# A change to a kernel

A Trainium2 kernel in raw Bass. Each change is traced through the code before it is run; then its result is given, and at the end why.

## The inputs

From the reference program:

~~~python
D_MODEL = 1024
BATCH = 1
SEQ = 512
DEPTH = 1
DEC_BATCH = 8
DEC_SEQ = 1
PAST_LEN = 1024
PAGE_SIZE = 128
SSD_EXPAND = 2
D_INNER = SSD_EXPAND * D_MODEL
SSD_HEAD_DIM = 64
SSD_HEADS = D_INNER // SSD_HEAD_DIM
SSD_GROUPS = 4
SSD_STATE = 128
CONV_W = 4
CONV_DIM = D_INNER + 2 * SSD_GROUPS * SSD_STATE
SSD_CHUNK = 128
DT_MIN = 0.001
DT_MAX = 0.1
N_HEADS = 16
N_KV_HEADS = 4
HEAD_DIM = 64
ATTN_WIDTH = N_HEADS * HEAD_DIM
KV_WIDTH = N_KV_HEADS * HEAD_DIM
IDX_HEADS = 8
IDX_DIM = 64
IDX_SCALE = (IDX_HEADS ** -0.5) * (IDX_DIM ** -0.5)
TOPK_MAX = 256
ROPE_THETA = 10000.0
Q_BLOCK = 128
D_FF = ((8 * D_MODEL // 3 + 255) // 256) * 256
EPS = 1e-6
IN_SIZES = (D_INNER, CONV_DIM, SSD_HEADS, ATTN_WIDTH, KV_WIDTH, KV_WIDTH,
            IDX_HEADS * IDX_DIM, IDX_DIM, IDX_HEADS, D_MODEL, D_MODEL)
N_IN = sum(IN_SIZES)
kernel_name = "hybrid_ssd_dsa_gated_decoder_step"
~~~

The reference program's inputs, by name, type and shape:

~~~text
x_prompt: float32 [1, 512, 1024]
x_sample: float32 [8, 1, 1024]
cache_k: float32 [1, 80, 128, 4, 64]
cache_v: float32 [1, 80, 128, 4, 64]
cache_idx_k: float32 [1, 80, 128, 64]
state_ssm: float32 [1, 8, 32, 64, 128]
state_conv: float32 [1, 8, 3, 3072]
page_table: int32 [8, 8]
g_mix_pre: float32 [1, 1024]
w_in: float32 [1, 1024, 9320]
g_idx_k: float32 [1, 64]
b_idx_k: float32 [1, 64]
conv_w: float32 [1, 4, 3072]
conv_b: float32 [1, 3072]
dt_bias: float32 [1, 32]
a_log: float32 [1, 32]
d_skip: float32 [1, 32]
g_ssd: float32 [1, 2048]
w_ssd_out: float32 [1, 2048, 1024]
w_attn_out: float32 [1, 1024, 1024]
w_o: float32 [1, 1024, 1024]
g_mix_post: float32 [1, 1024]
g_ffn_pre: float32 [1, 1024]
w_gate_up: float32 [1, 1024, 5632]
w_down: float32 [1, 2816, 1024]
g_ffn_post: float32 [1, 1024]
~~~

## The kernel

This version passes the check below. Parts that the changes do not touch are left out, as marked.

~~~python
from contextlib import ExitStack
import concourse.bass as bass
import numpy as np
from concourse import mybir
F32 = mybir.dt.float32
F32R = mybir.dt.float32r
I32 = mybir.dt.int32
ALU = mybir.AluOpType
ACT = mybir.ActivationFunctionType
AX_X = mybir.AxisListType.X
P = 128
D = 1024
TP = 512
NS = 8
T = TP + NS
HB = T // 2
NBLK = TP // P
KD = D // P
PAST, PAGE = 1024, 128
NPG = PAST // PAGE
DI = 2 * D
HS, HDS, GS, NST = 32, 64, 4, 128
RH = HS // GS
CW = 4
CD = DI + 2 * GS * NST
NX = DI // P
NC = CD // P
NH, NKV, HD = 16, 4, 64
AW, KW = NH * HD, NKV * HD
NQ = AW // P
IH, IDM = 8, 64
NI = IH * IDM // P
# ... lines 33 to 36 left out
DFF = ((8 * D // 3 + 255) // 256) * 256
NF = DFF // P
EPS = 1e-6
NEG = -1.0e30
GONE = -3.0e38
C_Z = 0
C_XBC = DI
C_DT = C_XBC + CD
C_Q = C_DT + HS
C_K = C_Q + AW
C_V = C_K + KW
C_QI = C_V + KW
C_KI = C_QI + IH * IDM
C_GA = C_KI + IDM + IH
C_GB = C_GA + D
NMISC = IDM + IH + HS
U_T, U_Q, U_X, U_Z, U_G = 0, 5, 5 + NI + NQ, 5 + NI + NQ + NC, 5 + NI + NQ + NC + NX
U_SO = U_G + 2 * KD
U_AO = U_SO + 2 * KD
U_WO = U_AO + KD
U_GU = U_WO + KD
# ... lines 58 to 60 left out
O_T = KD
# ... lines 62 to 65 left out
O_SO = O_G + 2 * KD
O_AO = O_SO + KD
O_WO = O_AO + KD
O_GU = O_WO + KD
O_DN = O_GU + 2 * NF
L_Y, L_A, L_M, L_F, L_AH = KD, KD + NX, KD + NX + NQ, 2 * KD + NX + NQ, 3 * KD + NX + NQ
N_Y, N_F = KD, KD + NX
Q_O, Q_X, Q_D = KD, 2 * KD, 3 * KD
DN_K = (8, 8, NF - 16)
K_ID, K_ONE, K_UT, K_ROT, K_CAUS = 0, P, 2 * P, 3 * P, 4 * P
# ... lines 76 to 81 left out
K_END = K_DGN + NS
# ... lines 83 to 101 left out
        rows = cos[b * P:(b + 1) * P] if b < 4 else cos[TP:]
        c[:len(rows), K_COSK + 32 * b:K_COSK + 32 * (b + 1)] = rows
        rows = sin[b * P:(b + 1) * P] if b < 4 else sin[TP:]
# ... lines 105 to 109 left out
class Core:
    def __init__(self, nc, ctx):
        base = nc.sbuf_base + (-nc.sbuf_base) % 64
        def at(name, shape, offset, dtype=F32):
            return nc.alloc_sbuf_tensor_at(name, [P] + shape, dtype, offset=base + offset)
# ... lines 115 to 117 left out
        self.cst = at("cst", [K_END], 24576)
        offset = 24576 + 4 * K_END
        def small(name, cols):
            nonlocal offset
            t = at(name, [cols], offset)
            offset += 4 * cols + (-4 * cols) % 32
            return t
        self.prm = small("prm", 168)
        self.bcp = small("bcp", 224)
        self.rst = small("rst", T)
# ... lines 128 to 134 left out
        self.neg_a = small("neg_a", HS)
        self.dcol = small("dcol", NX)
# ... lines 137 to 146 left out
        self.xds = small("xds", NX * NS)
# ... lines 148 to 152 left out
        self.eps = small("eps", 1)
        self.zero = small("zero", 1)
        self.mx = small("mx", 8)
        self.nb = small("nb", 8)
# ... lines 157 to 174 stand in the diff
        self.xtoks = at("xtoks", [D], r2 + 16384)
        self.sq = at("sq", [2, T], r2 + 20480)
# ... lines 177 to 186 stand in the diff
        self.vtok = at("vtok", [5, KW], r5 + 10400)
        self.misc = at("misc", [5, NMISC], r5 + 15520)
# ... lines 189 to 192 left out
        self.csr = at("csr", [CD], r8)
        self.ktok = at("ktok", [5, KW], r8)
# ... lines 195 to 211 left out
        self.pt = at("pt", [4, TP], r8 + 21504)
        self.eqs = at("eqs", [9 * P], r8)
# ... lines 214 to 221 stand in the diff
        self.cbm = at("cbm", [P], r5 + 8320)
        self.btok = at("btok", [P], r5 + 8832)
# ... lines 224 to 226 left out
        self.xdt = at("xdt", [512], r8 + 16512)
# ... lines 228 to 241 left out
        self.yah = at("yah", [NQ, T], r3, F32R)
        self.yal = at("yal", [NQ, T], r4 + 8320, F32R)
        self.mh = at("mh", [KD, T], r8, F32R)
        self.ml = at("ml", [KD, T], r8 + 16640, F32R)
# ... lines 246 to 250 left out
        self.fh = at("fh", [KD, T], r8, F32R)
        self.fl = at("fl", [KD, T], r8 + 16640, F32R)
        self.ah = at("ah", [NF, T], r1, F32R)
        self.al = at("al", [NF, T], r1 + 45760, F32R)
        self.gs = at("gs", [T], r5 + 8320)
# ... lines 256 to 262 stand in the diff
        def sem(name):
            return ctx.enter_context(nc.semaphore(name))
        self.acc_made = sem("acc_made")
        self.av_done = sem("av_done")
        self.bcb_in = sem("bcb_in")
        self.blank_made = sem("blank_made")
# ... lines 269 to 276 left out
        self.const_in = sem("const_in")
# ... lines 278 to 286 left out
        self.dve_step = sem("dve_step")
        self.ea_made = sem("ea_made")
        self.eps_made = sem("eps_made")
# ... lines 290 to 300 left out
        self.hd_made = sem("hd_made")
        self.hi_half_made = sem("hi_half_made")
        self.hi_made = sem("hi_made")
        self.hn_made = sem("hn_made")
        self.hst_copied = sem("hst_copied")
# ... lines 306 to 311 stand in the diff
        self.kdup_made = sem("kdup_made")
        self.ki_made = sem("ki_made")
# ... lines 314 to 318 left out
        self.kv_made = sem("kv_made")
# ... lines 320 to 325 left out
        self.lo_half_made = sem("lo_half_made")
# ... lines 327 to 332 left out
        self.out_done = sem("out_done")
# ... lines 334 to 336 left out
        self.prm_copied = sem("prm_copied")
# ... lines 338 to 345 stand in the diff
        self.qsm_made = sem("qsm_made")
# ... lines 347 to 357 left out
        self.sh_made = sem("sh_made")
        self.smask_made = sem("smask_made")
        self.split_done = sem("split_done")
        self.sq_ready = sem("sq_ready")
        self.ss_done = sem("ss_done")
        self.state_in = sem("state_in")
        self.state_out = sem("state_out")
        self.std_made = sem("std_made")
# ... lines 366 to 379 left out
        self.unit_done = sem("unit_done")
# ... lines 381 to 389 left out
        self.wid_made = sem("wid_made")
# ... lines 391 to 396 stand in the diff
        self.y_made = sem("y_made")
        self.yas_made = sem("yas_made")
        self.yd_done = sem("yd_done")
        self.yo_copied = sem("yo_copied")
        self.yo_done = sem("yo_done")
        self.yo_out = sem("yo_out")
        self.yot_done = sem("yot_done")
# ... lines 404 to 415 left out
def program(nc, io):
    with ExitStack() as ctx:
        k, s = Core(nc, ctx), Sems(nc, ctx)
        raw_in, psum_free = (s.raw_in0, s.raw_in1), (s.psum_free0, s.psum_free1)
        page_in, state_in, cb_in = (s.page_in0, s.page_in1), (s.hst_in0, s.hst_in1), (s.cb_in0, s.cb_in1)
        tail_out, g_in = (s.tail_out0, s.tail_out1), (s.g_in0, s.g_in1, s.g_in2, s.g_in3)
        v_in = (s.v_in0, s.v_in1, s.v_in2, s.v_in3, s.v_in4)
        ps, ST, YHT, YL, KP, VP = k.ps, k.ST, k.YHT, k.YL, k.KP, k.VP
        cache_k, cache_v = (io[n].rearrange("l n t g d -> l n t (g d)") for n in ("cache_k", "cache_v"))
        ident = k.cst[:, K_ID:K_ID + P]
        ones = k.cst[:, K_ONE:K_ONE + P]
        rot = k.cst[:, K_ROT:K_ROT + P]
        w_in = io["w_in"][0].rearrange("(k p) n -> p k n", p=P)
        def dram(name, shape):
            return nc.dram_tensor(name, shape, F32, kind="Internal").ap()
# ... lines 431 to 441 left out
        def halves(ap):
            return ap.rearrange("p (a n) -> p a n", a=2)
        def two_banks(bank):
            return ps[:, bank:bank + 2, :].rearrange("p a n -> p (a n)")[:, 0:T]
        page_table = k.pages[0:1, :].bitcast(I32)
        def load_pages(eng, b, dst, cache, sem, parts=(0, 1)):
            for part in parts:
                first, last = part * NPG // 2, cache.shape[1] - 1
                page = [eng.value_load(page_table[0:1, b * NPG + first + j:b * NPG + first + j + 1], min_val=0, max_val=last) for j in range(NPG // 2)]
                for j in range(NPG // 2):
                    eng.dma_start(dst[:, first + j, :], cache[0, bass.ds(page[j], 1)].rearrange("o t d -> t (o d)")).then_inc(sem, 16)
# ... lines 453 to 461 left out
        def _(sp):
            def load(slot, src, cols=P, first=0, nk=KD):
                sp.dma_start(k.raw[:, slot, 0:nk, first:first + cols], src).then_inc(raw_in[slot], 16)
            def unit(u, src, **kw):
                if u >= 2:
                    sp.wait_ge(s.split_done, u - 1)
                load(u % 2, src, **kw)
# ... lines 469 to 471 left out
            def unit_source(u):
# ... lines 473 to 479 left out
                first, u0 = (C_GA, U_G) if u >= U_G else (C_Z, U_Z)
# ... lines 481 to 487 stand in the diff
                (96, 0, io["conv_b"][0].rearrange("(m c) -> m c", c=P)),
                (120, 0, io["g_mix_pre"][0].rearrange("(m c) -> m c", c=P)),
# ... lines 490 to 493 left out
            ):
                sp.dma_start(pr[row:row + src.shape[0], slot, :], src).then_inc(s.const_in, 16)
            for col, n, src in ((0, HS, io["dt_bias"]), (32, HS, io["a_log"]), (64, HS, io["d_skip"]),
# ... lines 497 to 505 stand in the diff
            sp.dma_start(page_table, io["page_table"].rearrange("b g -> (b g)").unsqueeze(0)).then_inc(s.state_in, 16)
            unit(2, w_in[:, :, C_K + P:C_K + 2 * P])
            unit(3, w_in[:, :, C_V:C_V + P])
            sp.dma_start(io["conv_sample"][0, :, 0:CW - 2, :], io["state_conv"][0, :, 1:CW - 1, :]).then_inc(s.out_done, 16)
            for m in (KD - 2, KD - 1):
# ... lines 511 to 522 stand in the diff
                sp.dma_start(io["k_prompt"][0, 0, b * P:(b + 1) * P], kk[:, b]).then_inc(s.out_done, 16)
            sp.dma_start(io["k_sample"][0, :, 0], kk[0:NS, 4]).then_inc(s.out_done, 16)
# ... lines 525 to 528 left out
            sp.dma_start(io["idx_k_prompt"][0, 0].rearrange("(b p) d -> p b d", p=P), k.kln[:, 0:NBLK, 0, :]).then_inc(s.out_done, 16)
            sp.dma_start(io["idx_k_sample"][0, :, 0], k.kln[0:NS, 4, 0, :]).then_inc(s.out_done, 16)
# ... lines 531 to 542 stand in the diff
            sp.dma_start(d_dd, k.wid[0:NS, :]).then_inc(s.bounce_out, 16)
# ... lines 544 to 664 left out
            with sp.Fori(0, KD // 2) as i:
                for j in range(6):
                    k0, nk = sum(DN_K[:j % 3]), DN_K[j % 3]
# ... lines 668 to 674 stand in the diff
                else:
                    sp.dma_start(io["y_sample"][:, 0, cols], k.yout[0:NS, n, :]).then_inc(s.yo_out, 16)
# ... lines 677 to 679 left out
        def _(pool):
            pool.memset(k.zero[:], 0.0).then_inc(s.zero_made, 1)
            pool.wait_ge(s.zero_made, 1)
            def split(slot, arrived, made, used, cols=P, nk=KD):
                pool.wait_ge(raw_in[slot], arrived)
                if used is not None:
                    pool.wait_ge(s.unit_done, used)
                raw, hi, lo = (t[:, slot, 0:nk, 0:cols] for t in (k.raw, k.wh, k.wl))
                pool.tensor_tensor(hi, raw, k.zero[:].unsqueeze(1).to_broadcast([P, nk, cols]), ALU.add).then_inc(s.hi_made, 1)
                pool.wait_ge(s.hi_made, made)
                pool.tensor_tensor(lo, raw, hi.bitcast(F32), ALU.subtract).then_inc(s.split_done, 1)
            def arrived(u):
                return 16 * (u // 2 + 1 + (u % 2 == 0))
            for u in range(5):
                split(u % 2, arrived(u), u + 1, u - 1 if u >= 2 else None, cols=P if u else NMISC)
            def units(u0, n):
                with pool.Fori(0, n // 2) as i:
                    for j in range(2):
                        u = u0 + j
                        split(u % 2, arrived(u) + 16 * i, u + 1 + 2 * i, u - 1 + 2 * i)
# ... lines 700 to 706 stand in the diff
            with pool.Fori(0, KD // 2) as i:
                for j in range(6):
                    u = U_DN + j
                    split(u % 2, arrived(u) + 48 * i, u + 1 + 6 * i, u - 1 + 6 * i, nk=DN_K[j % 3])
        @block.tensor
# ... lines 712 to 740 stand in the diff
                    mm = pe.matmul(ps[:, 5 + h, 0:HB], ones, src[:, m % 2, h * HB:(h + 1) * HB], start=(m == 0), stop=(m == KD - 1))
                mm.then_inc(s.ss_done, 1)
            for m in range(KD):
                if m >= 2:
                    free(m)
                for b in range(NBLK):
                    pe.transpose(ps[:, 2 * (m % 2), b * P:(b + 1) * P], k.xtok[:, b, m * P:(m + 1) * P], ident)
                pe.transpose(ps[:, 2 * (m % 2) + 1, 0:NS], k.xtoks[0:NS, m * P:(m + 1) * P], ident[0:NS, 0:NS]).then_inc(s.xt_done, 1)
# ... lines 749 to 754 stand in the diff
                if u >= 2:
                    pe.wait_ge(s.kv_made, u - 1)
                a = 4 + 2 * (u % 2)
# ... lines 758 to 769 stand in the diff
                pe.wait_ge(psum_free[(O_Q + j) % 2], (O_Q + j) // 2 + i)
                pe.wait_ge(s.split_done, U_Q + j + 1 + 2 * i)
# ... lines 772 to 792 left out
            for g in range(NKV + 1):
                if g >= 2:
                    pe.wait_ge(s.kt_copied, g - 1)
                for b in range(5):
                    rows, bank = (P, 4 + 2 * (g % 2)) if b < 4 else (NS, 5 + 2 * (g % 2))
                    src = (k.kdup[0:rows, b, g] if g < NKV else k.kln[0:rows, b]).rearrange("p c d -> p (c d)")
                    tr = pe.transpose(ps[:, bank, b % 4 * P:b % 4 * P + rows], src, ident[0:rows, 0:rows])
                tr.then_inc(s.kt_done, 1)
            pe.wait_ge(s.kt_copied, NKV + 1)
# ... lines 802 to 812 stand in the diff
                    mm = pe.matmul(ps[:, 6, (b * NPG + 2 * q) * IH:(b * NPG + 2 * q + 2) * IH], k.kit[:, b % 2, q, :], qsi[:, b, :], start=True, stop=True)
# ... lines 814 to 828 left out
            for qb in range(1, NBLK):
                for h in range(IH):
                    if n >= 4:
                        pe.wait_ge(s.rel_made, n - 3)
                    f = 64 * (h % 2)
# ... lines 834 to 841 stand in the diff
                        unit((u0 + j) % 2, o0 + j, xh, xl).then_inc(s.unit_done, 1)
            projections(U_X, O_X, NC, h_hi, h_lo)
            for g in range(NC // 4):
# ... lines 845 to 849 left out
                for q in range(4):
                    tr = pe.transpose(ps[0:CW - 1 + NS, 4 + g % 2, q * P:(q + 1) * P], k.tail[:, 4 * g + q, :], ident)
                tr.then_inc(s.tail_done, 1)
            pe.wait_ge(s.conv_made, NC)
            for g in range(2 * GS):
                tr = pe.transpose(ps[0:NS, 6 + g // 4, g % 4 * P:(g % 4 + 1) * P], k.xbc[:, NX + g, TP:T], ident)
            tr.then_inc(s.tail_done, 1)
            for i in range(NBLK * NKV):
# ... lines 858 to 872 left out
                for r in range(4):
                    pe.wait_ge(s.p_made, 4 * i + r + 1)
                    for t in range(qb + 1):
# ... lines 876 to 883 stand in the diff
                                       start=(t == 0), stop=(t == qb))
                mm.then_inc(s.av_done, 1)
                pe.wait_ge(s.ytok_made, i + 1)
                for q in range(2):
                    tr = pe.transpose(ps[:, 5, q * P:(q + 1) * P], k.yat[:, q * P:(q + 1) * P], ident)
                tr.then_inc(s.yt_done, 1)
            def y_turn(st):
                pe.wait_ge(s.sy_made, st + 1)
                for q in range(4):
                    tr = pe.transpose(ps[:, 6, q * P:(q + 1) * P], k.sy[:, q * P:(q + 1) * P], ident)
# ... lines 894 to 962 left out
            pe.wait_ge(s.msks_made, 1)
# ... lines 964 to 970 stand in the diff
                    if b:
# ... lines 972 to 974 left out
                    for e in range(4):
                        n = 4 * q + e
                        tr = pe.transpose(ps[:, 4 + q, e * P:(e + 1) * P], KP[b % 2][:, n // 2, n % 2 * P:(n % 2 + 1) * P], ident)
# ... lines 978 to 992 left out
            for n in range(2 * KD):
# ... lines 994 to 1018 left out
                    row_values(1)
# ... lines 1020 to 1028 stand in the diff
                    if m >= 1:
                        square_sum(m - 1, src, before)
                square_sum(n - 1, src, before)
# ... lines 1032 to 1044 stand in the diff
                k0 = 0
                for q, nk in enumerate(DN_K):
                    u = U_DN + 3 * m + q
                    pe.wait_ge(s.split_done, u + 1)
# ... lines 1049 to 1059 stand in the diff
                        tr = pe.transpose(ps[0:rows, n % 4, e * P:(e + 1) * P], k.x1[:, 4 * q + e, b * P:b * P + rows], ident)
                    tr.then_inc(s.yot_done, 1)
        @block.scalar
        def _(act):
            def run(out, src, func, scale=1.0, bias=0.0, **kw):
# ... lines 1065 to 1070 stand in the diff
            copy(k.prm[:], ps[:, 4, 0:168]).then_inc(s.prm_copied, 1)
# ... lines 1072 to 1087 stand in the diff
            def by_feature(u):
                o, cols = O_T + u, P if u else NMISC
                act.wait_ge(s.unit_done, u + 1)
                copy(halves(k.kvf[0:cols, u, :]), pair(o)[0:cols]).then_inc(psum_free[o % 2], 1)
            def by_token(u):
                act.wait_ge(s.kv_turned, u + 1)
                a, cols = 4 + 2 * (u % 2), P if u else NMISC
                dst = k.vtok if u >= 3 else k.ktok if u else k.misc
                first = (u - 1) % 2 * P if u else 0
# ... lines 1097 to 1194 left out
            for i in range(NBLK * NKV):
                qb, g = i // NKV, i % NKV
                kq = (qb + 1) * P
# ... lines 1198 to 1211 stand in the diff
                run(halves(k.zst[:]), pair(O_Z + i), ACT.Tanh, scale=0.5).then_inc(s.zt_made, 1)
                act.wait_ge(s.yt_done, i + 1)
# ... lines 1214 to 1311 left out
            with act.Fori(0, NF) as i:
# ... lines 1313 to 1317 left out
                copy(k.ah[:, bass.ds(i, 1), :].rearrange("p o t -> p (o t)"), k.up[:]).then_inc(s.hi_half_made, 1)
            for m in range(KD):
# ... lines 1320 to 1326 stand in the diff
        def _(dve):
            count = [0]
            def step(ins):
                count[0] += 1
                ins.then_inc(s.dve_step, 1)
                dve.wait_ge(s.dve_step, count[0])
            tt, ts, stt = dve.tensor_tensor, dve.tensor_scalar, dve.scalar_tensor_tensor
            dve.memset(k.eps[:], EPS).then_inc(s.eps_made, 1)
            dve.memset(k.sct[:], NEG)
            dve.memset(k.qsi[:], 0.0)
# ... lines 1337 to 1353 stand in the diff
                scaled(0)
# ... lines 1355 to 1361 left out
            dve.wait_ge(s.std_made, 1)
            step(dve.reciprocal(k.rst[:], k.rst[:]))
# ... lines 1364 to 1369 stand in the diff
                step(tt(t1, src(hi), sin, ALU.mult))
# ... lines 1371 to 1447 left out
            rels = k.rels[:].rearrange("p (b g h) -> p b g h", b=NS, g=NPG)
# ... lines 1449 to 1459 left out
            dve.wait_ge(s.cum_made, 1)
# ... lines 1461 to 1466 stand in the diff
                acc = k.sc[:, qb - 1, 0:kq]
                for h in range(IH):
                    w = k.wis[:, qb * IH + h:qb * IH + h + 1]
                    dve.wait_ge(s.rel_made, n + 1)
                    rel = k.rel[:, n % 2, 0:kq]
                    if h == 0:
                        ins = ts(acc, rel, w, None, ALU.mult)
                    else:
                        dve.wait_ge(s.acc_made, n)
                        ins = stt(acc, rel, w, acc, ALU.mult, ALU.add)
# ... lines 1477 to 1530 left out
            for e in range(2):
                es = slice(64 * e, 64 * e + 64)
                dve.tensor_copy(k.dtb[es, :].rearrange("p (j b) -> p j b", b=NS), heads[es, e, 0])
                ins = dve.tensor_copy(k.deb[es, :].rearrange("p (j b) -> p j b", b=NS), heads[es, e, 1])
# ... lines 1535 to 1538 left out
            dve.wait_ge(s.xds_made, 1)
# ... lines 1540 to 1546 stand in the diff
                kq = (qb + 1) * P
                if i >= 1:
                    dve.wait_ge(s.nb_made, i)
                for r in range(4):
# ... lines 1551 to 1553 left out
                    ins = dve.tensor_tensor_reduce(k.sb[:, r, 0:kq], ps[:, 4 + r, 0:kq], masks[qb], 1.0, GONE, ALU.add, ALU.max, k.mx[:, r:r + 1])
# ... lines 1555 to 1557 left out
                ts(k.nb[:, 0:4], k.mx[:, 0:4], -SM_SCALE, None, ALU.mult).then_inc(s.nb_made, 1)
# ... lines 1559 to 1567 stand in the diff
                dve.wait_ge(s.av_done, i + 1)
                if i >= 1:
                    dve.wait_ge(s.yt_done, i)
                tt(k.yat[:].rearrange("p (r d) -> p r d", r=4), ps[:, 4, 0:4 * HD].rearrange("p (r d) -> p r d", r=4),
                   k.ri[:, 0:4].unsqueeze(2).to_broadcast([P, 4, HD]), ALU.mult).then_inc(s.ytok_made, 1)
# ... lines 1573 to 1596 stand in the diff
            tt(xs_s, by_tile(k.ysq), by_tile(k.ysm), ALU.add).then_inc(s.ysm_made, 1)
# ... lines 1598 to 1769 left out
    arrays, io = {}, {}
# ... lines 1771 to 1773 left out
        io[name] = nc.dram_tensor("in_" + name, a.shape, mybir.dt.from_np(a.dtype), kind="ExternalInput").ap()
    for name, shape in OUTPUTS:
        io[name] = nc.dram_tensor("out_" + name, shape, F32, kind="ExternalOutput").ap()
# ... lines 1777 to 1779 left out
~~~

## The check

Each version is built for the chip and then run in the instruction-level simulator with its race detector on. The run must end, and the outputs must be finite and agree with the reference within bounds. A version can fail by a data race, a semaphore race, a deadlock, NaN or inf, wrong values, a read of memory that it has not written, or a refusal by the build. The simulator fills memory that was never written with NaN and refuses most reads of bytes that still belong to an earlier tile. The race detector takes semaphore waits and drains, with what follows from them, as order. Queue order serves between TensorE's matmuls and transposes, except in the row-tile case below; on another engine it does not order a compute instruction's write after an earlier compute instruction's read, whatever the distance. It also counts as data races, when nothing orders them, two engines on one PSUM bank and 32-partition quadrant, reads included; two matmuls from different row tiles of one tiling mode into one bank and quadrant; and two Pool instructions in which different Q7 cores both read or both write the same 16 partitions, the cores being counted from each operand's start partition. A wait on an engine's compute instruction covers its earlier compute instructions. Most reads of SBUF or PSUM bytes last written under another tensor's name are refused, padding included.

## Change 1, to the kernel above

~~~diff
--- before.py
+++ after.py
@@ -157,18 +157,18 @@
         self.sm = small("sm", 8)
         self.ri = small("ri", 8)
         self.cumt = small("cumt", P)
-        self.lns = small("lns", 64)
+        self.rss = at("rss", [32], offset)
+        self.lns = small("lns", 32)
         self.pages = small("pages", 64)
         self.mxb = small("mxb", P)
         self.rsb = small("rsb", P)
-        self.rss = small("rss", 32)
         r1 = offset + (-offset) % 64
         r2 = r1 + 33280
         r3 = r2 + 33280
         r5 = r3 + 16640
         r4 = r5 + 22720
         r8 = r4 + 24960
-        assert r8 + 33280 <= nc.sbuf_usable_end - base
+        assert r8 + 33792 <= nc.sbuf_usable_end - base
         self.hh = at("hh", [KD, T], r1, F32R)
         self.hl = at("hl", [KD, T], r1 + 16640, F32R)
         self.xtok = at("xtok", [NBLK, D], r2)
@@ -177,10 +177,10 @@
         self.tmp = at("tmp", [2, T], r2 + 24640)
         self.xT = at("xT", [KD, T], r3)
         self.kvf = at("kvf", [5, T], r2)
-        self.ipg = at("ipg", [2, NPG, IDM], r2)
-        self.kit = at("kit", [2, NPG // 2, P], r2 + 4096)
-        self.rel = at("rel", [2, TP], r2 + 8192)
-        self.rels = at("rels", [NS * NPG * IH], r2 + 12288)
+        self.ipg = at("ipg", [NS, NPG, IDM], r2 + 10400)
+        self.kit = at("kit", [2, NPG // 2, P], r2 + 6144)
+        self.rel = at("rel", [2, TP], r2)
+        self.rels = at("rels", [NS * NPG * IH], r2 + 4096)
         self.xbc = at("xbc", [NC, T], r2)
         self.ktd = at("ktd", [NKV, T], r5)
         self.kid = at("kid", [T], r5 + 8320)
@@ -214,8 +214,7 @@
         self.runs = at("runs", [9 * P], r8 + 21504)
         self.bcb = at("bcb", [2 * GS * P], r4)
         self.ST = (at("state0", [8, P], r4 + 4096), at("state1", [8, P], r8 + 8192))
-        self.junk = at("junk", [P], r5 + 8320)
-        self.prods = at("prods", [7, P], r8 + 29696)
+        self.prods = at("prods", [8, P], r8 + 29696)
         self.yat = at("yat", [4 * HD], r5 + 8832)
         self.zst = at("zst", [T], r5 + 15520)
         self.ddb = at("ddb", [NS * 2 * HS], r5 + 15520)
@@ -256,7 +255,7 @@
         self.up = at("up", [T], r5 + 10400)
         self.dt = at("dt", [KD, T], r8)
         self.dsq = at("dsq", [2, T], r8 + 16640)
-        self.yout = at("yout", [10, 4 * P], r8)
+        self.yout = at("yout", [10, 4 * P], r1)
         self.ps = ctx.enter_context(nc.psum_tensor("psum", [P, 8, 512], F32))
 class Sems:
     def __init__(self, nc, ctx):
@@ -306,6 +305,7 @@
         self.hst_done = sem("hst_done")
         self.hst_in0 = sem("hst_in0")
         self.hst_in1 = sem("hst_in1")
+        self.idx_in = sem("idx_in")
         self.ipg_copied = sem("ipg_copied")
         self.ipg_done = sem("ipg_done")
         self.isc_done = sem("isc_done")
@@ -338,8 +338,7 @@
         self.prm_done = sem("prm_done")
         self.psum_free0 = sem("psum_free0")
         self.psum_free1 = sem("psum_free1")
-        self.pt_copied_a = sem("pt_copied_a")
-        self.pt_copied_v = sem("pt_copied_v")
+        self.pt_copied = sem("pt_copied")
         self.pt_done = sem("pt_done")
         self.q_made = sem("q_made")
         self.qsi_made = sem("qsi_made")
@@ -391,6 +390,7 @@
         self.x1_made = sem("x1_made")
         self.xT_out = sem("xT_out")
         self.x_in = sem("x_in")
+        self.xb_made = sem("xb_made")
         self.xds_made = sem("xds_made")
         self.xt_done = sem("xt_done")
         self.xw_made = sem("xw_made")
@@ -481,7 +481,11 @@
                 return w_in[:, :, first + (u - u0) * P:first + (u - u0 + 1) * P]
             def tile_out(o):
                 sp.wait_ge(psum_free[o % 2], o // 2 + 1)
-            sp.dma_start(k.cst[:], io["constants"]).then_inc(s.const_in, 16)
+            sp.dma_start(k.cst[:, 0:K_UT], io["constants"][:, 0:K_UT]).then_inc(s.x_in, 16)
+            for b in range(NBLK):
+                sp.dma_start(k.xtok[:, b, :], io["x_prompt"][0, b * P:(b + 1) * P, :]).then_inc(s.x_in, 16)
+            sp.dma_start(k.xtoks[0:NS, :], io["x_sample"][:, 0, :]).then_inc(s.x_in, 16)
+            sp.dma_start(k.cst[:, K_UT:], io["constants"][:, K_UT:]).then_inc(s.const_in, 16)
             pr = k.tmp[:, :, 0:P]
             for row, slot, src in (
                 (0, 0, io["conv_w"][0].rearrange("j (m c) -> (j m) c", c=P)),
@@ -497,9 +501,6 @@
                                 (96, IDM, io["g_idx_k"]), (160, IDM, io["b_idx_k"])):
                 sp.dma_start(k.bcp[:, col:col + n], src.to_broadcast([P, n])).then_inc(s.const_in, 16)
             sp.dma_start(k.csr[0:NS * (CW - 1), :], io["state_conv"][0].rearrange("b j c -> (b j) c")).then_inc(s.state_in, 16)
-            for b in range(NBLK):
-                sp.dma_start(k.xtok[:, b, :], io["x_prompt"][0, b * P:(b + 1) * P, :]).then_inc(s.x_in, 16)
-            sp.dma_start(k.xtoks[0:NS, :], io["x_sample"][:, 0, :]).then_inc(s.x_in, 16)
             load(0, w_in[:, :, C_KI:C_KI + IDM + IH], cols=IDM + IH)
             load(0, w_in[:, :, C_DT:C_DT + HS], cols=HS, first=IDM + IH)
             unit(1, w_in[:, :, C_K:C_K + P])
@@ -511,12 +512,14 @@
                 tile_out(O_X0 + m)
             sp.dma_start(d_xT, k.xT[:]).then_inc(s.xT_out, 16)
             unit(4, w_in[:, :, C_V + P:C_V + 2 * P])
-            for m in range(NI):
-                unit(U_Q + m, w_in[:, :, C_QI + m * P:C_QI + (m + 1) * P])
-            with sp.Fori(0, NQ // 2) as i:
-                for j in range(2):
-                    sp.wait_ge(s.split_done, U_Q + NI + j - 1 + 2 * i)
-                    load((U_Q + NI + j) % 2, w_in[:, :, bass.ds(C_Q + j * P + 2 * P * i, P)])
+            sp.wait_ge(s.state_in, 32)
+            sp.wait_ge(s.lo_half_made, KD)
+            parts = [(b, part) for b in range(NS) for part in range(2)]
+            for m in range(NI + NQ):
+                first = C_QI + m * P if m < NI else C_Q + (m - NI) * P
+                unit(U_Q + m, w_in[:, :, first:first + P])
+                for b, part in parts[m * len(parts) // (NI + NQ):(m + 1) * len(parts) // (NI + NQ)]:
+                    load_pages(sp, b, k.ipg[:, b], io["cache_idx_k"], s.idx_in, parts=(part,))
             sp.wait_ge(s.kdup_made, 1)
             kk = k.kdup[:, :, :, 0, :]
             for b in range(NBLK):
@@ -531,12 +534,6 @@
             early_outs = 10 * 16
             unit(U_X, w_in[:, :, C_XBC:C_XBC + P])
             unit(U_X + 1, w_in[:, :, C_XBC + P:C_XBC + 2 * P])
-            sp.wait_ge(s.state_in, 32)
-            sp.wait_ge(s.kv_made, 5)
-            for b in range(NS):
-                if b >= 2:
-                    sp.wait_ge(s.ipg_done, b - 1)
-                load_pages(sp, b, k.ipg[:, b % 2], io["cache_idx_k"], page_in[b % 2])
             sp.wait_ge(s.sct_copied, 1)
             sp.dma_start(d_ss, k.mxb[0:72, :]).then_inc(s.bounce_out, 16)
             sp.wait_ge(s.sdd_made, 1)
@@ -668,7 +665,7 @@
                     sp.wait_ge(s.split_done, U_DN + j - 1 + 6 * i)
                     load((U_DN + j) % 2, w_dn[:, k0:k0 + nk, bass.ds(P * (j // 3) + 2 * P * i, P)], nk=nk)
             for n in range(10):
-                b, cols = n // 2, slice(4 * P * (n % 2), 4 * P * (n % 2 + 1))
+                b, cols = n % 5, slice(4 * P * (n // 5), 4 * P * (n // 5 + 1))
                 sp.wait_ge(s.yo_copied, n + 1)
                 if b < NBLK:
                     sp.dma_start(io["y_prompt"][0, b * P:(b + 1) * P, cols], k.yout[:, n, :]).then_inc(s.yo_out, 16)
@@ -700,7 +697,22 @@
             units(U_Q, U_X + 2 - U_Q)
             units(U_X + 2, NC - 2)
             units(U_Z, 2)
-            units(U_Z + 2, NBLK * NKV)
+            for i in range(NBLK * NKV):
+                b, hf = i // 2, i % 2
+                pool.wait_ge(s.bcb_in, 16 * (b + 1))
+                if i == 0:
+                    pool.wait_ge(s.xds_made, 1)
+                else:
+                    pool.wait_ge(s.sh_made, i)
+                xdt = k.xds[:].rearrange("p (j b) -> p j b", b=NS)[:, 8 * hf:8 * hf + 8, b:b + 1].rearrange("p (g q) o -> p g (q o)", g=2)
+                pool.tensor_tensor(k.prods[:].rearrange("p (g q) n -> p g q n", g=2), xdt.unsqueeze(3).to_broadcast([P, 2, 4, NST]),
+                                   k.bcb[:, 2 * hf * P:(2 * hf + 2) * P].rearrange("p (g n) -> p g n", g=2).unsqueeze(2).to_broadcast([P, 2, 4, NST]),
+                                   ALU.mult).then_inc(s.xb_made, 1)
+                u = U_Z + 2 + i
+                split(u % 2, arrived(u), u + 1, u - 1)
+                pool.wait_ge(s.xb_made, i + 1)
+                pool.wait_ge(s.hd_made, i + 1)
+                pool.tensor_tensor(ST[i % 2][:], ST[i % 2][:], k.prods[:], ALU.add).then_inc(s.hn_made, 1)
             units(U_G + 2, 2 * KD)
             units(U_SO + 2, 2 * KD + KD)
             units(U_WO + 2, KD - 2 + 2 * NF)
@@ -712,29 +724,19 @@
         def _(pe):
             def free(o, i=0):
                 pe.wait_ge(psum_free[o % 2], o // 2 + i)
-            def mm3(out, ah, al, bh, bl, n, first=True, last=True):
+            def mm3(out, ah, al, bh, bl, n, first=True, last=True, ready=None):
                 for q, (a, b) in enumerate(((ah, bh), (ah, bl), (al, bh))):
                     for t in range(n):
+                        if ready is not None and q < 2:
+                            pe.wait_ge((s.hi_half_made, s.lo_half_made)[q], ready + t + 1)
                         mm = pe.matmul(out, a(t), b(t), start=first and q == 0 and t == 0, stop=last and q == 2 and t == n - 1)
                 return mm
-            def unit(slot, o, xh, xl, n=KD, k0=0, hs=(0, 1), first=True, last=True, cols=P):
+            def unit(slot, o, xh, xl, n=KD, k0=0, hs=(0, 1), first=True, last=True, cols=P, ready=None):
                 for h in hs:
                     mm = mm3(ps[0:cols, 2 * (o % 2) + h, 0:HB], lambda t: k.wh[:, slot, t, 0:cols], lambda t: k.wl[:, slot, t, 0:cols],
-                             lambda t: xh(k0 + t)[:, h * HB:(h + 1) * HB], lambda t: xl(k0 + t)[:, h * HB:(h + 1) * HB], n, first, last)
+                             lambda t: xh(k0 + t)[:, h * HB:(h + 1) * HB], lambda t: xl(k0 + t)[:, h * HB:(h + 1) * HB], n, first, last, ready if h == hs[0] else None)
                 return mm
-            pe.wait_ge(s.const_in, 13 * 16)
-            pr = k.tmp[:, :, 0:P]
-            pe.transpose(ps[:, 4, 0:P], pr[:, 0, :], ident)
-            pe.transpose(ps[:, 4, P:P + 40], pr[0:40, 1, :], ident[0:40, 0:40]).then_inc(s.prm_done, 1)
-            pe.wait_ge(s.state_in, 32)
-            rows = NS * (CW - 1)
-            for m in range(NC):
-                if m == 20:
-                    pe.wait_ge(s.prm_copied, 1)
-                out = ps[:, 7, m * rows:(m + 1) * rows] if m < 20 else ps[:, 4, (m - 20) * rows:(m - 19) * rows]
-                tr = pe.transpose(out, k.csr[0:rows, m * P:(m + 1) * P], ident[0:rows, 0:rows])
-            tr.then_inc(s.prm_done, 1)
-            pe.wait_ge(s.x_in, 16 * 5)
+            pe.wait_ge(s.x_in, 16 * 6)
             def square_sum(m, src, before=0):
                 pe.wait_ge(s.sq_ready, before + m + 1)
                 for h in range(2):
@@ -749,6 +751,18 @@
                 if m >= 1:
                     square_sum(m - 1, k.sq)
             square_sum(KD - 1, k.sq)
+            pe.wait_ge(s.const_in, 13 * 16)
+            pr = k.tmp[:, :, 0:P]
+            pe.transpose(ps[:, 4, 0:P], pr[:, 0, :], ident)
+            pe.transpose(ps[:, 4, P:P + 40], pr[0:40, 1, :], ident[0:40, 0:40]).then_inc(s.prm_done, 1)
+            pe.wait_ge(s.state_in, 32)
+            rows = NS * (CW - 1)
+            for m in range(NC):
+                if m == 20:
+                    pe.wait_ge(s.prm_copied, 1)
+                out = ps[:, 7, m * rows:(m + 1) * rows] if m < 20 else ps[:, 4, (m - 20) * rows:(m - 19) * rows]
+                tr = pe.transpose(out, k.csr[0:rows, m * P:(m + 1) * P], ident[0:rows, 0:rows])
+            tr.then_inc(s.prm_done, 1)
             def turn(u):
                 cols = P if u else NMISC
                 pe.wait_ge(psum_free[(O_T + u) % 2], (O_T + u) // 2 + 1)
@@ -758,12 +772,11 @@
                 for b in range(NBLK):
                     pe.transpose(ps[:, a, b * P:b * P + cols], k.kvf[0:cols, u, b * P:(b + 1) * P], ident[0:cols, 0:cols])
                 pe.transpose(ps[0:NS, a + 1, 0:cols], k.kvf[0:cols, u, TP:T], ident[0:cols, 0:cols]).then_inc(s.kv_turned, 1)
-            pe.wait_ge(s.lo_half_made, KD)
             pe.wait_ge(s.prm_copied, 2)
             for u in range(5):
                 free(O_T + u)
                 pe.wait_ge(s.split_done, u + 1)
-                unit(u % 2, O_T + u, h_hi, h_lo, cols=P if u else NMISC).then_inc(s.unit_done, 1)
+                unit(u % 2, O_T + u, h_hi, h_lo, cols=P if u else NMISC, ready=None if u else 0).then_inc(s.unit_done, 1)
                 if u >= 1:
                     turn(u - 1)
             def query_unit(j, i):
@@ -802,11 +815,12 @@
             pe.wait_ge(s.qsi_made, 1)
             qsi = k.qsi[:].rearrange("p (b n) -> p b n", b=NS)
             for b in range(NS):
-                pe.wait_ge(page_in[b % 2], 16 * NPG * (b // 2 + 1))
+                if b == 0:
+                    pe.wait_ge(s.idx_in, 16 * NPG * NS)
                 if b >= 2:
                     pe.wait_ge(s.ipg_copied, b - 1)
                 for q in range(NPG // 2):
-                    tr = pe.transpose(ps[:, 4 + b % 2, q * P:(q + 1) * P], k.ipg[:, b % 2, 2 * q:2 * q + 2, :].rearrange("p g d -> p (g d)"), ident)
+                    tr = pe.transpose(ps[:, 4 + b % 2, q * P:(q + 1) * P], k.ipg[:, b, 2 * q:2 * q + 2, :].rearrange("p g d -> p (g d)"), ident)
                 tr.then_inc(s.ipg_done, 1)
                 pe.wait_ge(s.ipg_copied, b + 1)
                 for q in range(NPG // 2):
@@ -834,8 +848,13 @@
                     pe.matmul(ps[:, 4 + n % 4, 0:(qb + 1) * P], k.qall[f:f + 64, h // 2, qb * P:(qb + 1) * P], k.kid[f:f + 64, 0:(qb + 1) * P],
                               start=True, stop=True).then_inc(s.isc_done, 1)
                     n += 1
-            def projections(u0, o0, n, xh, xl):
-                with pe.Fori(0, n // 2) as i:
+            def projections(u0, o0, n, xh, xl, ready=None):
+                if ready is not None:
+                    for j in range(2):
+                        free(o0 + j)
+                        pe.wait_ge(s.split_done, u0 + j + 1)
+                        unit((u0 + j) % 2, o0 + j, xh, xl, ready=None if j else ready).then_inc(s.unit_done, 1)
+                with pe.Fori(0 if ready is None else 1, n // 2) as i:
                     for j in range(2):
                         pe.wait_ge(psum_free[(o0 + j) % 2], (o0 + j) // 2 + i)
                         pe.wait_ge(s.split_done, u0 + j + 1 + 2 * i)
@@ -876,8 +895,7 @@
                         tr = pe.transpose(ps[:, 4 + r, t * P:(t + 1) * P], k.sb[:, r, t * P:(t + 1) * P], ident)
                     tr.then_inc(s.pt_done, 1)
                 unit(u % 2, o, h_hi, h_lo, hs=(1,)).then_inc(s.unit_done, 1)
-                pe.wait_ge(s.pt_copied_a, 2 * (i + 1))
-                pe.wait_ge(s.pt_copied_v, 2 * (i + 1))
+                pe.wait_ge(s.pt_copied, 4 * (i + 1))
                 for r in range(4):
                     for t in range(qb + 1):
                         mm = pe.matmul(ps[:, 4, r * HD:(r + 1) * HD], k.pt[:, r, t * P:(t + 1) * P], k.vtok[:, t, g * HD:(g + 1) * HD],
@@ -964,7 +982,7 @@
             qsm = k.qsm[:].rearrange("p (a b h) -> p a b h", a=2, b=NS)
             pr = k.lg[:].rearrange("p (b e h) -> p b e h", b=NS, h=NH)
             def row_keys(b):
-                pe.wait_ge(page_in[b % 2], 16 * NPG * (NS // 2 + b // 2 + 1))
+                pe.wait_ge(page_in[b % 2], 16 * NPG * (b // 2 + 1))
                 if b == 0:
                     pe.wait_ge(s.gstd_made, GS + 1)
                 for q in range(4):
@@ -1020,9 +1038,7 @@
                 if n >= NS + 3:
                     row_values(n - NS - 1)
             row_values(NS - 1)
-            pe.wait_ge(s.lo_half_made, L_A + NQ)
-            projections(U_AO, O_AO, KD, lambda t: k.yah[:, t, :], lambda t: k.yal[:, t, :])
-            pe.wait_ge(s.lo_half_made, L_M + KD)
+            projections(U_AO, O_AO, KD, lambda t: k.yah[:, t, :], lambda t: k.yal[:, t, :], ready=L_A)
             def project_and_square(n, units, src, before):
                 for m in range(n):
                     units(m)
@@ -1032,13 +1048,12 @@
             def wo_tile(m):
                 free(O_WO + m)
                 pe.wait_ge(s.split_done, U_WO + m + 1)
-                unit((U_WO + m) % 2, O_WO + m, lambda t: k.mh[:, t, :], lambda t: k.ml[:, t, :]).then_inc(s.unit_done, 1)
+                unit((U_WO + m) % 2, O_WO + m, lambda t: k.mh[:, t, :], lambda t: k.ml[:, t, :], ready=None if m else L_M).then_inc(s.unit_done, 1)
             project_and_square(KD, wo_tile, k.osq, Q_O)
             pe.wait_ge(s.std_made, 2)
             for m in range(KD):
                 square_sum(m, k.osq2, Q_X)
-            pe.wait_ge(s.lo_half_made, L_F + KD)
-            projections(U_GU, O_GU, 2 * NF, lambda t: k.fh[:, t, :], lambda t: k.fl[:, t, :])
+            projections(U_GU, O_GU, 2 * NF, lambda t: k.fh[:, t, :], lambda t: k.fl[:, t, :], ready=L_F)
             pe.wait_ge(s.lo_half_made, L_AH + NF)
             def dn_tile(m):
                 free(O_DN + m)
@@ -1049,11 +1064,10 @@
                     unit(u % 2, O_DN + m, lambda t: k.ah[:, t, :], lambda t: k.al[:, t, :], n=nk, k0=k0, first=(q == 0), last=(q == 2)).then_inc(s.unit_done, 1)
                     k0 += nk
             project_and_square(KD, dn_tile, k.dsq, Q_D)
-            pe.wait_ge(s.y_made, KD)
-            for b in range(5):
-                rows = P if b < 4 else NS
-                for q in range(2):
-                    n = 2 * b + q
+            for q in range(2):
+                pe.wait_ge(s.y_made, 4 * (q + 1))
+                for b in range(5):
+                    rows, n = P if b < NBLK else NS, 5 * q + b
                     if n >= 4:
                         pe.wait_ge(s.yo_copied, n - 3)
                     for e in range(4):
@@ -1065,6 +1079,12 @@
                 return act.activation(out, src, func, bias=bias, scale=scale, **kw)
             def copy(out, src):
                 return act.activation(out, src, ACT.Copy)
+            for m in range(KD):
+                act.wait_ge(s.xt_done, m + 1)
+                copy(k.xT[:, m, :], two_banks(2 * (m % 2))).then_inc(psum_free[m % 2], 1)
+            act.wait_ge(s.ss_done, KD)
+            act.wait_ge(s.eps_made, 1)
+            run(halves(k.rst[:]), ps[:, 5:7, 0:HB], ACT.Sqrt, scale=1.0 / D, bias=k.eps[:]).then_inc(s.std_made, 1)
             act.wait_ge(s.const_in, 13 * 16)
             run(k.neg_a[:], k.bcp[:, 32:64], ACT.Exp).then_inc(s.ea_made, 1)
             act.wait_ge(s.prm_done, 1)
@@ -1072,16 +1092,6 @@
             act.wait_ge(s.prm_done, 2)
             copy(k.stT[:, 0:20, :].rearrange("p m r -> p (m r)"), ps[:, 7, 0:480])
             copy(k.stT[:, 20:24, :].rearrange("p m r -> p (m r)"), ps[:, 4, 0:96]).then_inc(s.prm_copied, 1)
-            for m in range(KD):
-                act.wait_ge(s.xt_done, m + 1)
-                copy(k.xT[:, m, :], two_banks(2 * (m % 2))).then_inc(psum_free[m % 2], 1)
-                if m >= 2:
-                    act.wait_ge(s.ss_done, m - 1)
-                act.wait_ge(psum_free[m % 2], m // 2 + 1)
-                run(k.sq[:, m % 2, :], k.xT[:, m, :], ACT.Square).then_inc(s.sq_ready, 1)
-            act.wait_ge(s.ss_done, KD)
-            act.wait_ge(s.eps_made, 1)
-            run(halves(k.rst[:]), ps[:, 5:7, 0:HB], ACT.Sqrt, scale=1.0 / D, bias=k.eps[:]).then_inc(s.std_made, 1)
             for m in range(KD):
                 act.wait_ge(s.tmp_made, m + 1)
                 copy(k.hh[:, m, :], k.tmp[:, m % 2, :]).then_inc(s.hi_half_made, 1)
@@ -1198,14 +1208,14 @@
                 act.wait_ge(s.nb_made, i + 1)
                 for r in range(4):
                     run(k.sb[:, r, 0:kq], k.sb[:, r, 0:kq], ACT.Exp, scale=SM_SCALE, bias=k.nb[:, r:r + 1], accum_out=k.sm[:, r:r + 1]).then_inc(s.p_made, 1)
+                for r in range(4):
+                    act.wait_ge(s.pt_done, 4 * i + r + 1)
+                    copy(k.pt[:, r, 0:kq], ps[:, 4 + r, 0:kq]).then_inc(s.pt_copied, 1)
                 act.wait_ge(state_in[i % 2], 16 * (i // 2 + 1))
                 for q in range(8):
                     j = 8 * (i % 2) + q
                     ins = run(ST[i % 2][:, q, :], ST[i % 2][:, q, :], ACT.Copy, scale=k.deb[:, j * NS + i // 2:j * NS + i // 2 + 1])
                 ins.then_inc(s.hd_made, 1)
-                for r in range(2):
-                    act.wait_ge(s.pt_done, 4 * i + r + 1)
-                    copy(k.pt[:, r, 0:kq], ps[:, 4 + r, 0:kq]).then_inc(s.pt_copied_a, 1)
                 act.wait_ge(s.unit_done, U_Z + i + 1)
                 if i >= 1:
                     act.wait_ge(s.z_out, 16 * i)
@@ -1320,7 +1330,7 @@
                 out_squares(m, O_DN + m, U_DN + 3 * (m + 1), k.dt, k.dsq, Q_D)
             root(Q_D + KD)
             for n in range(10):
-                rows = P if n < 8 else NS
+                rows = P if n % 5 < NBLK else NS
                 act.wait_ge(s.yot_done, n + 1)
                 copy(k.yout[0:rows, n, :], ps[0:rows, n % 4, :]).then_inc(s.yo_copied, 1)
         @block.vector
@@ -1337,17 +1347,11 @@
             dve.memset(k.qsm[:], 0.0)
             dve.memset(k.mx[:], 0.0).then_inc(s.rot_free, 1)
             dve.memset(k.nb[:], 0.0).then_inc(s.q_made, 1)
-            dve.wait_ge(s.prm_done, 2)
-            for t in (k.ktok, k.vtok, k.misc):
-                ins = dve.memset(t[:, 4, :], 0.0)
-            ins.then_inc(s.blank_made, 1)
-            dve.wait_ge(s.const_in, 13 * 16)
-            skips = k.bcp[:, 64:96].rearrange("p (j e) -> p j e", e=2)
-            for e in range(2):
-                ins = dve.tensor_copy(k.dcol[64 * e:64 * e + 64, :], skips[64 * e:64 * e + 64, :, e])
-            step(ins)
-            dve.wait_ge(s.ea_made, 1)
-            step(ts(k.neg_a[:], k.neg_a[:], -1.0, None, ALU.mult))
+            for m in range(KD):
+                dve.wait_ge(psum_free[m % 2], m // 2 + 1)
+                if m >= 2:
+                    dve.wait_ge(s.ss_done, m - 1)
+                tt(k.sq[:, m % 2, :], k.xT[:, m, :], k.xT[:, m, :], ALU.mult).then_inc(s.sq_ready, 1)
             def norm_split(n, src, gain, rstd, tmp, hi, lo, tmp_made, hi_made, lo_made, n0=0):
                 def scaled(m):
                     stt(tmp[:, m % 2, :], src(m), gain(m), rstd, ALU.mult, ALU.mult).then_inc(tmp_made, 1)
@@ -1364,6 +1368,17 @@
             dve.wait_ge(s.prm_copied, 1)
             norm_split(KD, lambda m: k.xT[:, m, :], lambda m: k.prm[:, 120 + m:121 + m], k.rst[:], k.tmp,
                        lambda m: k.hh[:, m, :], lambda m: k.hl[:, m, :], s.tmp_made, s.hi_half_made, s.lo_half_made)
+            dve.wait_ge(s.prm_done, 2)
+            for t in (k.ktok, k.vtok, k.misc):
+                ins = dve.memset(t[:, 4, :], 0.0)
+            ins.then_inc(s.blank_made, 1)
+            dve.wait_ge(s.const_in, 13 * 16)
+            skips = k.bcp[:, 64:96].rearrange("p (j e) -> p j e", e=2)
+            for e in range(2):
+                ins = dve.tensor_copy(k.dcol[64 * e:64 * e + 64, :], skips[64 * e:64 * e + 64, :, e])
+            step(ins)
+            dve.wait_ge(s.ea_made, 1)
+            step(ts(k.neg_a[:], k.neg_a[:], -1.0, None, ALU.mult))
             def rope(src, out, cos, sin, t0, t1):
                 lo, hi = slice(0, 32), slice(32, 64)
                 tt(t0, src(lo), cos, ALU.mult)
@@ -1461,6 +1476,7 @@
             tt(k.wdec[:], ps[:, 4, P:2 * P], k.cum[:], ALU.subtract).then_inc(s.tot_made, 1)
             dve.wait_ge(s.ew_made, 1)
             step(tt(k.wdec[:], k.wdec[:], k.dts[:, 0:P], ALU.mult))
+            dve.wait_ge(s.out_done, 10 * 16)
             n = 0
             for qb in range(1, NBLK):
                 kq = (qb + 1) * P
@@ -1540,7 +1556,6 @@
             dve.wait_ge(s.bounce_in, 2 * 16)
             dve.wait_ge(s.bounce_out, 4 * 16)
             step(dve.tensor_copy(k.wks[0:NS, :], k.scs[0:NS, :]))
-            JUNK = [k.junk[:]] + [k.prods[:, q, :] for q in range(7)]
             masks = [k.cst[:, K_CAUS:K_CAUS + P], k.mask[:, 0:256], k.mask[:, 256:640], k.mask[:, 640:1152]]
             for i in range(NBLK * NKV):
                 qb, g = i // NKV, i % NKV
@@ -1559,9 +1574,7 @@
                 for q in range(2):
                     step(dve.max(k.m8[0:NS, 24:32], k.wks[0:NS, :]))
                     step(dve.match_replace(k.wks[0:NS, :], k.m8[0:NS, 24:32], k.wks[0:NS, :], GONE))
-                for r in (2, 3):
-                    dve.wait_ge(s.pt_done, 4 * i + r + 1)
-                    dve.tensor_copy(k.pt[:, r, 0:kq], ps[:, 4 + r, 0:kq]).then_inc(s.pt_copied_v, 1)
+                dve.wait_ge(s.pt_done, 4 * i + 4)
                 if i >= 1:
                     dve.wait_ge(s.ytok_made, i)
                 step(dve.reciprocal(k.ri[:, 0:4], k.sm[:, 0:4]))
@@ -1573,24 +1586,15 @@
                 dve.wait_ge(s.zt_made, i + 1)
                 stt(halves(k.zst[:]), halves(k.zst[:]), 1.0, pair(O_Z + i), ALU.add, ALU.mult).then_inc(psum_free[(O_Z + i) % 2], 1)
                 b, hf = i // 2, i % 2
-                dve.wait_ge(s.bcb_in, 16 * (b + 1))
-                dve.wait_ge(s.hd_made, i + 1)
-                for q in range(8):
-                    j = 8 * hf + q
-                    gg = j // 4
-                    ins = stt(ST[i % 2][:, q, :], k.bcb[:, gg * P:(gg + 1) * P], k.xds[:, j * NS + b:j * NS + b + 1], ST[i % 2][:, q, :], ALU.mult, ALU.add)
-                ins.then_inc(s.hn_made, 1)
                 dve.wait_ge(s.hn_made, i + 1)
-                if i >= 1:
-                    dve.wait_ge(s.sh_made, i)
                 for q in range(8):
                     j = 8 * hf + q
                     gg = GS + j // 4
-                    ins = dve.tensor_tensor_reduce(JUNK[q], ST[i % 2][:, q, :], k.bcb[:, gg * P:(gg + 1) * P], 1.0, 0.0, ALU.mult, ALU.add,
+                    ins = dve.tensor_tensor_reduce(k.prods[:, q, :], ST[i % 2][:, q, :], k.bcb[:, gg * P:(gg + 1) * P], 1.0, 0.0, ALU.mult, ALU.add,
                                                    k.ysm[:, j * NS + b:j * NS + b + 1])
                 ins.then_inc(s.sh_made, 1)
             assert NBLK * NKV * 2 * 8 == TOPK_S
-            dve.wait_ge(s.pt_copied_a, 2 * NBLK * NKV)
+            dve.wait_ge(s.pt_copied, 4 * NBLK * NKV)
             dve.wait_ge(s.sh_made, NBLK * NKV)
             taken(NS, k.scs[0:NS, :], k.m8[0:NS, 31:32], k.wks[0:NS, :], k.eqs[0:NS, :], k.runs[0:NS, :], k.thr[0:NS, 4:5], TOPK_S).then_inc(s.smask_made, 1)
             step(tt(by_tile(k.ysq), xs_s, k.dcol[:].unsqueeze(2).to_broadcast([P, NX, NS]), ALU.mult))
~~~

### Trace

1. Inventory, in diff order.
   - Layout: `rss` now shares `lns`'s start and `lns` shrinks to 32. `ipg` grows to 8 slots at r2+10400; `kit`, `rel` and `rels` move. `junk` goes, `prods` gets 8 rows, `yout` moves to r1.
   - Semaphores: `idx_in` and `xb_made` are new. `pt_copied` replaces two.
   - SP: constants are split in two, x loads come first, index pages are loaded between query weights, output order changes.
   - Pool: the state update's multiply and add are added.
   - PE: parameter transposes come after x transposes, `ready` waits are added, `pt_copied` and `row_keys` counts change, the output order changes.
   - ACT: xT copies come first, squares go, all four `pt` copies are here.
   - DVE: squares are added, blanks and `dcol` come later, an `out_done` wait is added, the `hn_made` work and two `pt` copies go.

2. Space. `prods` ends at 29696 + 8·128·4 = 33792, which is the new assert. It needs 512 more bytes, while `lns` gives back 128 and `rss` 128. The net is about 256 bytes; the total depends on omitted lines. `pt` ends at 21504 + 8192 = 29696, so it only touches `prods`. The uses of `lns` and `rss` are left out.

3. Start, constants. `x_in` gets identity/ones, four x blocks and the samples: 6·16 = 96, and PE waits for `16 * 6`. `const_in` keeps one `cst` transfer, so 13·16 still holds. PE reads only `ident` and `ones` before the `const_in` wait. Columns from `K_UT` come under `const_in`.

4. Do the squares on DVE race?
   - m=0: ACT copies xT[0] and raises psum_free0 to 1; DVE waits for 1 and writes sq[0].
   - m=2: DVE needs `ss_done` 1, so PE has read slot 0.
   - m=7: psum_free1 is 4 and `ss_done` is 6. PE transposes tile m before `square_sum(m-1)`, so no cycle forms.
   - ACT reads banks 5 and 6 after `ss_done` 8, while PE's parameter transposes use banks 4 and 7. `turn(0)` writes banks 4 and 5 only after `prm_copied` 2, which ACT raises after its Sqrt.

5. DVE overwrites `tmp`, where the parameters landed. Its `prm_copied` 1 follows ACT's `prm_done` 1, hence PE's reads. The blank memset of `ktok` overlaps `csr`; `prm_done` 2 still precedes it.

6. `ready=0`. The first half of unit 0 waits `hi_half_made` t+1 in pass q=0 and `lo_half_made` t+1 in q=1. Pass q=2 re-reads high halves. The second half needs nothing new.
   - For `L_A`, `L_M` and `L_F` the scheme requires that high counts run like low ones. The attention and mix producers are left out.
   - The peeled first pair waits `free(o0+j)`, the same value as trip i=0, and the loop starts at 1.

7. Index pages. `ipg` is 8·8·64·4 = 16384 bytes, r2+10400 to 26784. `kvf` ends exactly at 10400. Underneath lie parts of `xtok`, `xtoks`, `sq` and `tmp`.
   - SP waits `lo_half_made` 8. DVE's last low half follows ACT's last `tmp` read, all `ss_done`, and all x transposes.
   - Could a rope temporary live in `tmp` or `sq` after that? The temporaries' names are left out.
   - Parts: m=0 takes parts[0:1], m=5 parts[6:8], m=11 parts[14:16]; all 16 calls occur. Each is 4 pages, so 64·16 = 1024, and PE waits `16 * NPG * NS` = 1024. It is the full total, so partial completions cannot pass it.
   - `unit` waits `split_done` u-1, which matches the removed loop's value.

8. `kit` (6144–10240), `rels` (4096–6144) and `rel` (0–4096) are disjoint and lie under `kvf`. PE's `ipg_done` follows its reads of `kvf` in order. `rel` now lies under xbc tiles 0 and 1 instead of 3 to 5. The wait before the xbc writes is left out.

9. `page_in` lost 4 rounds of 8 pages per slot, and `row_keys` drops `NS // 2`. Round b=0 waits 128, b=7 waits 512. These agree.

10. DVE's `out_done` 160 matches `early_outs = 10 * 16`. SP issues those before `unit(U_X)`, so they do not hang on scoring. Whether an eleventh increment could come before is in omitted lines; the printed next steps on SP use `bounce_out`.

11. Pool operands, i=0: b=0, hf=0. xds has columns j=0..7, viewed as [P,2,4] and broadcast over 128. `bcb` is [P,2,1,128] broadcast over q. The output is [P,2,4,128]. Three free dimensions fit the 3-D patterns of the tensor_tensor layout, and all operands are in SBUF, float32. For i=1 the groups are 2 and 3, as `j // 4` gave. The grouping `(q o)` has o of size 1 and adds no stride.

12. Are `prods` and `ST` ordered?
   - i=0: Pool waits `bcb_in` 16 and `xds_made` 1, writes `prods`, splits, waits `xb_made` 1 and `hd_made` 1, adds into ST[0], raises `hn_made` to 1. DVE waits `hn_made` 1 before using `prods` as scratch and reading ST.
   - i=7: Pool waits `sh_made` 7, so DVE's iteration 6 is finished before `prods` is rewritten.
   - i=15: it ends at `hn_made` 16 and `sh_made` 16.
   - DVE lost its own `bcb_in` and `hd_made` waits; both are carried by `hn_made`. Every Pool operand starts at partition 0, and the `xb_made` wait orders write and read on Pool. Earlier owners of the `prods` bytes are left out.

13. Can the loop lock?
   - Pool at i waits `unit_done` U_Z+i+1, raised by PE's iteration i before `pt_copied`.
   - That unit needs `split_done` U_Z+i+1, made by Pool at i-2.
   - Pool at i-2 needs `sh_made` i-2 from DVE's iteration i-3. ACT raises `hd_made` after the `pt` copies, whose transposes do not need Pool's iteration i. All edges point backwards.

14. `pt`. ACT copies r=0..3 after `pt_done` 4i+r+1; PE waits 4(i+1). DVE's read of `sm` is covered by `pt_done` 4i+4, since PE waited for `p_made`. DVE reads bank 4 for `yat` only after `av_done`, after ACT's bank reads. The final `runs` overlap `pt`; `pt_copied` 64 covers ACT's writes and the earlier `av_done` 16 covers PE's reads.

15. Output. n = 5q+b: n=0 gives b=0, n=4 gives samples, n=9 gives samples with columns 512–1023. ACT, SP and PE agree. `yout` (20480 bytes at r1) covers `ah`; ACT writes after `yot_done`, and PE's last `ah` reads precede that. At `y_made` 4 PE reads x1 tiles 0–3 while DVE writes 4–7 and may use `dt` at r8, no longer under `yout`. Banks 0–3 were emptied before the final root.

16. Weighing. No printed line yields a fault. The riskiest new access is Pool's write of `prods` against DVE's scratch use, closed by `pool.wait_ge(s.sh_made, i)` and `dve.wait_ge(s.hn_made, i + 1)`. What stays open is in omitted lines: the new neighbours of `ipg` and `rel`, which would give a data race, and the high-half counts. The forecast is a pass.

Verdict before the run: it passes the check (chance of passing: 68 in 100).

### Result

The version passed the check.

## Why change 1 passed

A near version failed with a data race:

~~~text
RaceCondition: Single-core race (core 0)
WRITE(yout_191) without proper synchronization with prior op READ(dt_189) which is DVE instruction #1464, but this WRITE is only synchronized with DVE instructions through #1462.
Prior Instruction I-14540 : DVE TensorTensor wait:S[dve_step]>=214 out=[dt.float32@x1_181_set+2080:[[4160, 128], [1, 520]]] in=[dt.float32@x1_181_set+2080:[[4160, 128], [1, 520]], dt.float32@dt_189_set+2080:[[4160, 128], [1, 520]]] op=AluOpType.add  update:S[y_made]++1
[cut]
~~~

From that version to this one:

~~~diff
--- before.py
+++ after.py
@@ -256,5 +256,5 @@
         self.dt = at("dt", [KD, T], r8)
         self.dsq = at("dsq", [2, T], r8 + 16640)
-        self.yout = at("yout", [10, 4 * P], r8)
+        self.yout = at("yout", [10, 4 * P], r1)
         self.ps = ctx.enter_context(nc.psum_tensor("psum", [P, 8, 512], F32))
 class Sems:
~~~

The near version broke in the tail. PE now turns the output in two passes under `pe.wait_ge(s.y_made, 4 * (q + 1))`, so in the first pass the writes of `yout` are ordered only after DVE's adds for tiles 0 to 3. DVE may still be working on tiles 4 to 7.

The near version kept `self.yout = at("yout", [10, 4 * P], r8)`, over `dt` at r8. Its message names the read of `dt` at element offset 2080. That is 4·520, tile 4, bytes 8320 to 10400 of the region. The add is DVE #1464, while the write is covered only through #1462, likely tile 3's add. The message does not print which `yout` slot wrote. Likely it is n=4, bytes 8192 to 10240: it is the only slot in the first pass that reaches tile 4.

The line that holds is `self.yout = at("yout", [10, 4 * P], r1)`. Its 20480 bytes lie inside `ah` (45760 bytes at r1). PE's last matmuls on `ah` come before its output transposes, and ACT writes only after `act.wait_ge(s.yot_done, n + 1)`. The Trainium skill's TensorE page states that matmuls start and complete in program order.

The deciding rule, from the check's text and the message, is that reused bytes need a wait covering the earlier reader on another engine.

The trace in hindsight. Step 15 decided it: it saw that DVE "may use `dt` at r8, no longer under `yout`", and ordered the `ah` reads before ACT's writes. The near run confirms that this danger was real. It did not work out the overlapping slot and tile.

Step 15's "Banks 0–3 were emptied before the final root" rests on left-out ACT lines. Steps 2, 6, 7, 8, 10 and 12 also left points open on left-out lines. The pass settles, for the simulator, the space total, the high-half counts and the new neighbours of the moved buffers. It settles nothing about the chip.

To carry over. When one wait for all tiles is split into partial waits, check every buffer written after the first partial wait for bytes that the unfinished tiles still read, counting slots and tiles in bytes.
